# A change to a kernel

A Trainium2 kernel in raw Bass. Each change is traced through the code before it is run; then its result is given, and at the end why.

## The inputs

From the reference program:

~~~python
D_MODEL = 1024
BATCH = 1
SEQ = 1024
DEPTH = 1
HEAD_DIM = 64
SSM_WIDTH = 3 * D_MODEL // 8
FFT_WIDTH = D_MODEL // 4
ATT_WIDTH = D_MODEL - SSM_WIDTH - FFT_WIDTH
SSM_GROUP = 16
SSM_GROUPS = SSM_WIDTH // SSM_GROUP
SSM_STATE = 64
FFT_HEADS = FFT_WIDTH // HEAD_DIM
N_Q_HEADS = ATT_WIDTH // HEAD_DIM
N_KV_HEADS = 2
GQA_GROUP = N_Q_HEADS // N_KV_HEADS
KV_WIDTH = N_KV_HEADS * HEAD_DIM
IN_WIDTH = SSM_WIDTH + FFT_WIDTH + ATT_WIDTH + 2 * KV_WIDTH
WINDOW = 128
BLOCK = 128
KV_SPAN = 3 * BLOCK
D_FF = ((8 * D_MODEL // 3 + 255) // 256) * 256
DT_MIN = 1e-3
DT_MAX = 1e-1
RMS_EPS = 1e-6
NEG_INF = -1e30
PLE_DIM = 256
A_Q_HEADS = 8
A_KV_HEADS = 2
A_GROUP = A_Q_HEADS // A_KV_HEADS
A_WINDOW = 128
B_HEADS = 8
B_PATTERNS = ((128, 1), (512, 4), (2048, 16))
N_HEADS_TOTAL = A_Q_HEADS + B_HEADS
A_Q = A_Q_HEADS * HEAD_DIM
A_KV = A_KV_HEADS * HEAD_DIM
B_W = B_HEADS * HEAD_DIM
D_IN = A_Q + 2 * A_KV + 3 * B_W
D_MIX = A_Q + B_W
D_FF_2 = 2816
NUM_BUCKETS = 32
def setup_inputs(seed=0):
    out = dict(first_inputs(seed))
    for name, value in second_inputs(seed + 1).items():
        if name != "x":
            out[name + "_2"] = value
    return out
def setup_inputs(seed=0):
    import zlib
    import numpy as np
    out = dict(_drawn_inputs(seed))
    spreads = {}
    factors = {'b_ada': 2.981,
     'lam_re': 64.0,
     'log_dt': 24.352,
     'conv_b': 8.0,
     'ffn1_post_g_2': 3.534,
     'sinks_2': 8.0,
     'ffn2_pre_g_2': 3.091,
     'ffn2_post_g_2': 4.49,
     'ple_pre_g_2': 23.616,
     'lam_im': 8.0,
     'b_re': 8.0,
     'b_im': 8.0,
     'c_re': 8.0,
     'c_im': 8.0,
     'ple_post_g_2': 3.883}
    for name, (base, spread) in spreads.items():
        noise = np.random.default_rng([zlib.crc32(name.encode()), seed]).standard_normal(out[name].shape)
        drawn = base * np.exp(spread * noise) if base else spread * noise
        out[name] = __import__('jax').numpy.asarray(drawn.astype(out[name].dtype))
    for name, factor in factors.items():
        out[name] = (out[name] * factor).astype(out[name].dtype)
    return out
~~~

## The kernel

This version passes the check below. Parts that the changes do not touch are left out, as marked.

~~~python
import itertools
from contextlib import ExitStack
import concourse.bass as bass
from concourse import mybir
F32, F32R = mybir.dt.float32, mybir.dt.float32r
ACT, ALU, AX = mybir.ActivationFunctionType, mybir.AluOpType, mybir.AxisListType
P = 128
KB = 1024
SBUF0 = 16512
SEQ, D, HD = 1024, 1024, 64
KT = D // P
TT = SEQ // P
FF = 2816
FT = FF // P
# ... lines 15 to 21 left out
W_B, W_A = 1152, 384
ds = bass.ds
def repeat(e, n, u, body):
    turns = n // u
    if turns > 1:
        with e.Fori(0, turns) as i:
            for j in range(u):
                body(i * u + j, j, i)
    else:
        for j in range(turns * u):
            body(j, j, 0)
    for j in range(turns * u, n):
        body(j, j % u, j // u)
# ... lines 35 to 60 left out
def build(nc, t, out, last=6):
    ctx = ExitStack()
    with ctx:
# ... lines 64 to 66 left out
        def S(name):
            if name not in sems:
                sems[name] = ctx.enter_context(nc.semaphore(name))
            return sems[name]
# ... lines 71 to 103 left out
        aT = at("aT", [P, 2, FT, 512], F32, 0)
# ... lines 105 to 134 left out
        G_UP = [seg("up0", "pair", cols(t["w_up"]), FT)]
        G_DN = [[seg("dn0", "rows", rows(t["w_down"][0]), FT // 2) for _ in range(2)]]
        G_UP += [seg("up1", "pair", cols(t["ffn1_w_gu_2"]), FT)]
        G_DN += [[seg("dn1", "rows", rows(t["ffn1_w_down_2"][0]), FT // 2) for _ in range(2)]]
        G_Z2 = seg("z2", "cols", cols(t["w_in_2"]), 9)
        G_OUT2 = [seg("out2", "rows", rows(t["w_out_2"][0]), 4) for _ in range(2)]
        G_UP += [seg("up2", "pair", cols(t["ffn2_w_gu_2"]), FT)]
        G_DN += [[seg("dn2", "rows", rows(t["ffn2_w_down_2"][0]), FT // 2) for _ in range(2)]]
# ... lines 143 to 169 left out
        def stream_load(e, first, end):
            for _, kind, ap, n, g0 in segs:
                lo, hi = max(first, g0), min(end, g0 + n)
                if lo < hi:
                    repeat(e, hi - lo, NBUF, lambda i, j, turn: load_chunk(
                        e, kind, ap, i + (lo - g0), i + lo, (lo + j) % NBUF))
        def stream_split(e, first, end):
            def body(i, j, turn, g0, n, both=True):
                b = (g0 + j) % NBUF
                if both:
                    wait_alone(e, S(f"w_loaded{b}"), turn * 32 + 32 * ((g0 + j) // NBUF + 1), S("idc"))
# ... lines 181 to 187 left out
            if first <= G_DFT < end:
                stream_split(e, first, G_DFT)
                repeat(e, min(end, G_GLU) - G_DFT, NBUF, lambda i, j, turn: body(i, j, turn, G_DFT, 2048, False))
# ... lines 191 to 195 left out
            if first < end:
                repeat(e, end - first, NBUF, lambda i, j, turn: body(i, j, turn, first, 2048))
# ... lines 198 to 696 left out
        def down_pe(e, p):
            for grp in range(2):
                g0 = NG_G[p][grp]
                s0 = DN_S[p] + grp * 11
                def chunk(g, m, j0, first, end):
                    b = (s0 + j0) % 3
                    e.wait_ge(S("a_split"), s0 + 1 + m)
                    lhs = lambda kk, i: (a_hi[b][:, kk, i * P:(i + 1) * P], a_lo[b][:, kk, i * P:(i + 1) * P])
                    rows_chunk_pe(e, g, (g0 + j0) % NBUF, lhs, ("n_tmp", p * 8) if grp else ("f_out", freed), first, end, p)
                freed = [1 + FT * (F_OF[p] + 1)] * 2 + [2 + FT * (F_OF[p] + 1)] * 2
                chunk(g0, 0, 0, True, False)
                repeat(e, 9, 3, lambda i, j, turn: chunk(i + (g0 + 1), i + 1, 1 + j, False, False))
                chunk(g0 + 10, 10, 10, False, True)
        DN_S = {1: 0, 2: 22, 4: 44}
        def split_a(e, p, grp, m, j0, act):
            s0 = DN_S[p] + grp * 11
            b = (s0 + j0) % 3
            src = aT[:, grp].rearrange("p (m k) n -> p m k n", k=2)[:, ds(m, 1), :, :].rearrange("p o k n -> p (o k) n")
            if act:
                g = NG_G[p][grp] + m
                wait_alone(e, S("w_used"), g - 2, S("idc"))
                e.activation(a_hi[b][:], src, ACT.Copy).then_inc(S("a_hi"), 1)
            else:
                e.wait_ge(S("a_hi"), s0 + 1 + m)
                e.tensor_tensor(a_lo[b][:], src, a_hi[b][:].bitcast(F32), ALU.subtract).then_inc(S("a_split"), 1)
        def down_act(e, p):
            post_load_act(e, p)
            e.wait_ge(S("f_out"), 2 + FT * (F_OF[p] + 1))
            repeat(e, 9, 3, lambda i, j, turn: split_a(e, p, 0, i + 2, 2 + j, True))
            for m in range(2):
                split_a(e, p, 1, m, m, True)
            post_load1_act(e, p)
            for T in range(4):
                post_sq_act(e, p, T)
            split_a(e, p, 1, 2, 2, True)
            for T in range(4):
                post_store_act(e, p, T)
                norm_sq_act(e, p + 1, T)
            split_a(e, p, 1, 3, 3, True)
            split_a(e, p, 1, 4, 4, True)
            for T in (0, 2):
                norm_scale_act(e, p + 1, T)
            repeat(e, 6, 3, lambda i, j, turn: split_a(e, p, 1, i + 5, 5 + j, True))
            e.wait_ge(S("a_split"), DN_S[p] + 22)
            tail_act(e, p)
        def down_dve(e, p):
            repeat(e, 9, 3, lambda i, j, turn: split_a(e, p, 0, i + 2, 2 + j, False))
            for m in range(2):
                split_a(e, p, 1, m, m, False)
            for T in range(4):
                post_dve(e, p, T)
            split_a(e, p, 1, 2, 2, False)
            for T in range(4):
                norm_r_dve(e, p + 1, T)
            split_a(e, p, 1, 3, 3, False)
            split_a(e, p, 1, 4, 4, False)
            e.wait_ge(S("m_r"), (p + 1) * 8 + 4)
            for T in (1, 3):
                norm_scale_dve(e, p + 1, T)
            repeat(e, 6, 3, lambda i, j, turn: split_a(e, p, 1, i + 5, 5 + j, False))
            tail_dve(e, p)
        F_OF = {1: 0, 2: 1, 4: 2}
        P_OF = (1, 2, 4)
        def tail_act(e, p):
            post_sq_act(e, p, 4)
            post_sq_act(e, p, 5)
            norm_out_act(e, p + 1, 0)
            for T in (4, 5):
                post_store_act(e, p, T)
                norm_sq_act(e, p + 1, T)
            post_sq_act(e, p, 6)
            post_sq_act(e, p, 7)
            if p == 4:
                ple_turned_act(e)
            for T in (6, 7):
                post_store_act(e, p, T)
                norm_sq_act(e, p + 1, T)
            for T in (4, 6):
                norm_scale_act(e, p + 1, T)
            norm_out_act(e, p + 1, 1)
        def tail_dve(e, p):
            post_dve(e, p, 4)
            post_dve(e, p, 5)
            norm_out_dve(e, p + 1, 0)
            post_dve(e, p, 6)
            post_dve(e, p, 7)
            if p == 4:
                ple_turned_dve(e)
            for T in range(4, 8):
                norm_r_dve(e, p + 1, T)
            e.wait_ge(S("m_r"), (p + 1) * 8 + TT)
            for T in (5, 7):
                norm_scale_dve(e, p + 1, T)
# ... lines 790 to 797 stand in the diff
            for T in range(4):
                post_store_act(e, p, T)
                norm_sq_act(e, p + 1, T)
            for T in (0, 2):
                norm_scale_act(e, p + 1, T)
            tail_act(e, p)
        def out_dve(e, p):
            for T in range(4):
                post_dve(e, p, T)
            for T in range(4):
                norm_r_dve(e, p + 1, T)
            e.wait_ge(S("m_r"), (p + 1) * 8 + 4)
            for T in (1, 3):
                norm_scale_dve(e, p + 1, T)
            tail_dve(e, p)
        def up_part(e, i, b, o, halves):
            wh, wl = w_view(b, "cols", "hi"), w_view(b, "cols", "lo")
            for m in range(2):
                for k in range(KT):
                    mm = three(e, [PS[:, o + 2 * m + h, :] for h in halves],
                               (wh[:, k, m * P:(m + 1) * P], wl[:, k, m * P:(m + 1) * P]),
                               [pair_of(k, h) for h in halves], k == 0, k == KT - 1)
            return mm
        def up_pe(e, f):
            g0, n = G_UP[f], NORM_OF[f]
            def part(u):
                b, m = (g0 + u // 2) % NBUF, u % 2
                wh, wl = w_view(b, "cols", "hi"), w_view(b, "cols", "lo")
                return lambda k: (wh[:, k, m * P:(m + 1) * P], wl[:, k, m * P:(m + 1) * P])
            first_pe(e, n, [(g0 + u // 2, part(u), "w_used" if u % 2 else None) for u in range(4)])
            def chunk(i, j, turn):
                e.wait_ge(S("w_split"), i + (g0 + 3))
                e.wait_ge(S("f_out"), i + (3 + FT * f))
                up_part(e, i, (g0 + 2 + j) % NBUF, 4 * (j % 2), [0, 1]).then_inc(S("w_used"), 1)
            repeat(e, FT - 2, 6, chunk)
        NORM_OF = [1, 2, 4]
        def up_act(e, f):
            for h in range(2):
                e.wait_ge(S(f"x_st{h}"), 64 * NORM_OF[f])
            def chunk(i, j, turn):
                o = 4 * (j % 2)
                gate, val = PSr[:, o * 512:(o + 2) * 512], PSr[:, (o + 2) * 512:(o + 4) * 512]
                e.wait_ge(S("w_used"), i + (G_UP[f] + 1))
                if isinstance(i, int) and i == FT - 1:
                    for m in range(2):
                        split_a(e, P_OF[f], 0, m, m, True)
                wait_alone(e, S("f_out"), i + (2 + FT * f), S("idc"))
                if f:
                    e.activation(act1[:], gate, ACT.Silu).then_inc(S("f_act"), 1)
                    return
                one = lambda c: vec[:, ds(i + c, 1)]
                e.activation(act1[:], gate, ACT.Identity, scale=one(VC["conv_w"] + 2 * FT), bias=one(VC["conv_b"]))\
                 .then_inc(S("f_act"), 1)
                e.activation(aT[:, :, ds(i, 1), :].rearrange("p h o n -> p h (o n)"), val.rearrange("p (h n) -> p h n", h=2), ACT.Identity,
                             scale=one(VC["conv_w"] + 3 * FT), bias=one(VC["conv_b"] + FT)).then_inc(S("f_act"), 1)
                e.wait_ge(S("f_tap"), i * 6 + 2)
                e.activation(act1[:], act1[:], ACT.Gelu_apprx_tanh).then_inc(S("f_gelu"), 1)
            repeat(e, FT, 6, chunk)
        def up_dve(e, f):
            def chunk(i, j, turn):
                o = 4 * (j % 2)
                gate, val = PSr[:, o * 512:(o + 2) * 512], PSr[:, (o + 2) * 512:(o + 4) * 512]
                a = aT[:, :, ds(i, 1), :].rearrange("p h o n -> p h (o n)")
                both = lambda v: v.rearrange("p (h n) -> p h n", h=2)
                last_one = isinstance(i, int) and i == FT - 1
                if last_one:
                    split_a(e, P_OF[f], 0, 0, 0, False)
                if f:
                    e.wait_ge(S("f_act"), i + (2 * FT + 1 + FT * (f - 1)))
                    e.tensor_tensor(a, both(act1[:]), both(val), ALU.mult).then_inc(S("f_out"), 1)
                    if last_one:
                        split_a(e, P_OF[f], 0, 1, 1, False)
                    return
                one = lambda tap, c: vec[:, ds(i + (VC["conv_w"] + (2 * tap + c) * FT), 1)]
                tap = lambda dst, src, w: e.scalar_tensor_tensor(dst, src, w, dst, ALU.mult, ALU.add).then_inc(S("f_tap"), 1)
                e.wait_ge(S("f_act"), i * 2 + 1)
                tap(act1[:, 1:], gate[:, 0:SEQ - 1], one(0, 0))
                e.wait_ge(S("f_tap"), i * 6 + 1)
                tap(act1[:, 0:SEQ - 1], gate[:, 1:], one(2, 0))
                e.wait_ge(S("f_act"), i * 2 + 2)
                tap(a[:, 0, 1:], val[:, 0:511], one(0, 1))
                tap(a[:, 1, :], val[:, 511:SEQ - 1], one(0, 1))
                e.wait_ge(S("f_tap"), i * 6 + 4)
                tap(a[:, 0, :], val[:, 1:513], one(2, 1))
                tap(a[:, 1, 0:511], val[:, 513:], one(2, 1))
                if last_one:
                    split_a(e, P_OF[f], 0, 1, 1, False)
                e.wait_ge(S("f_gelu"), i + 1)
                e.wait_ge(S("f_tap"), i * 6 + 6)
                e.tensor_tensor(a, both(act1[:]), a, ALU.mult).then_inc(S("f_out"), 1)
            repeat(e, FT, 6, chunk)
        u_nat = at("u_nat", [P, CH, SSM_W], F32, 32 * KB)
        fT = at("fT", [P, 2, SEQ], F32, 52 * KB)
        zh = [at(f"zh{i}", [P, SEQ], F32R, i * 4 * KB) for i in range(2)]
        zl = [at(f"zl{i}", [P, SEQ], F32R, 8 * KB + i * 4 * KB) for i in range(2)]
        zv = at("zv", [P, SEQ], F32, 16 * KB)
        vbias = at("vbias", [P, 640], F32, 20 * KB)
        Z1 = [(0, "u", 0, P, 0, 0, 0), (0, "u", P, P, 0, 0, 1), (1, "u", 0, P, 0, 0, 2), (1, "f", P, P, 0, 0, 0),
              (2, "f", 0, P, 0, 0, 1), (2, "q", P, P, 0, 0, 0), (3, "q", 0, P, 0, 0, 1), (3, "m", 0, P, 0, 0, 2),
              (3, "q", P, P, 0, 0, 2), (4, "p", 0, P, 0, 0, 0), (4, "k", 0, P, 0, 0, 3), (4, "m", 0, P, 0, 0, 3),
              (4, "p", 0, P, 0, 0, 1), (4, "t", 0, P, 0, 8, 0), (4, "t", 0, P, 0, 8, 1), (4, "v", P, P, 0, 8, 0),
              (4, "t", 0, P, 0, 8, 2), (4, "m", 0, P, 0, 0, 4)]
        u_tr = at("u_tr", [P, 3, SEQ], F32, 16 * KB)
        Z2 = [(0, "q", 0, P, 0, 0, 0), (0, "q", P, P, 0, 0, 1), (1, "q", 0, P, 0, 0, 2), (1, "q", P, P, 0, 0, 3),
              (2, "k", 0, P, 0, 0, 4), (2, "v", P, P, 0, 8, 0)]
        Z2 += [(3 + r // 2, "q" if r < 4 else "k", r % 2 * P, P, 0, 0, 5 + r) for r in range(8)]
        Z2 += [(7 + c, "v", 0, 256, 4 * h, 4, P + 256 * c) for c in range(2) for h in range(2)]
        ZS = [(Z1, G_Z1), (Z2, G_Z2)]
        Z_TO_DRAM = [[w for w, s in enumerate(slots) if s[1] in "qkv"] for slots, _ in ZS]
        def z_slots(z):
            slots, _ = ZS[z]
            own = [[w for w, s in enumerate(slots_) if s[1] not in "mp"] for slots_, _ in ZS]
            last = lambda k, w: max(x for x in own[k] if ZS[k][0][x][0] == ZS[k][0][w][0]) == w
            inner = sum(not last(k, w) for k in range(z) for w in own[k])
            kept = sum(len(Z_TO_DRAM[k]) for k in range(z))
            for w, s in enumerate(slots):
                end = s[1] not in "mp" and last(z, w)
                yield w, s, end, inner, kept
                inner += s[1] not in "mp" and not end
                kept += s[1] in "qkv"
        def z_count(z, w, kinds):
            return sum(1 for k, s in enumerate(ZS[z][0]) if k < w and s[1] in kinds)
        def z_freed(e, z, w):
            kind = ZS[z][0][w][1]
            if kind in "uft":
                e.wait_ge(S("z_uf"), z_count(z, w + 1, "uft"))
            elif kind == "m":
                e.wait_ge(S("mod_v"), 1 + z_count(z, w + 1, "m"))
            elif kind == "p":
                e.wait_ge(S("pw_ev"), z_count(z, w + 1, "p") + 1)
            elif z and kind == "v":
                e.wait_ge(S("z_vs"), z_count(z, w + 1, "v"))
            else:
                e.wait_ge(S("z_lo"), z_count(z, w + 1, "qkv") + (len(Z_TO_DRAM[0]) if z else 0))
        def z_all_freed(e, z):
            for w in range(len(ZS[z][0]) - 4, len(ZS[z][0])):
                z_freed(e, z, w)
        def z_pe(e, z):
            slots, g0 = ZS[z]
            n = 0 if z == 0 else 3
            def part(c, c0, width):
# ... lines 939 to 1158 left out
        def ssm_turns(e, body):
            body(0, 0, 0)
            body(1, 1, 0)
            repeat(e, TURNS - 2, 2, lambda i, j, turn: body(i + 2, j, turn))
        def ssm_act(e):
            e.wait_ge(S("ff_y2"), 4)
            e.dma_start(drow[:], t["d_skip"][0].partition_broadcast(P)).then_inc(S("ss_ld"), 16)
            def turn_(i, j, turn):
# ... lines 1167 to 1210 left out
        def ssm_sp(e):
            def turn_(i, j, turn):
# ... lines 1213 to 1232 left out
        def ssm_pool(e):
# ... lines 1234 to 1245 left out
            def turn_(i, j, turn):
# ... lines 1247 to 1270 left out
        def ssm_pe(e):
            e.wait_ge(S("ff_y2"), 4)
            def turn_(i, j, turn):
# ... lines 1274 to 1333 left out
        def ssm_dve(e):
# ... lines 1335 to 1341 left out
            def turn_(i, j, turn):
# ... lines 1343 to 1382 left out
            for m in range(3):
                e.wait_ge(S("ss_yh"), 2 * m + 2)
                for hf in range(2):
                    e.tensor_tensor(LO(m, hf), yT[:, m, hf * 512:hf * 512 + 512], HI(m, hf).bitcast(F32), ALU.subtract).then_inc(S("ss_yl"), 1)
            e.wait_ge(S("w_used"), G_GLU + 1)
            for m in range(3):
                e.wait_ge(S("gl_s"), m + 1)
                e.tensor_tensor(yT[:, m, :], yT[:, m, :], sig[:, m, :], ALU.mult).then_inc(S("gl_y"), 1)
                e.wait_ge(S("gl_h"), 2 * m + 2)
                for hf in range(2):
                    e.tensor_tensor(LO(m, hf), yT[:, m, hf * 512:hf * 512 + 512], HI(m, hf).bitcast(F32), ALU.subtract).then_inc(S("gl_l"), 1)
        class Head:
            def __init__(self, q_row, k_row, k_ver, v_col, v_ver, row, slot, half, tab, off, width, keys, sink):
                self.q_row, self.k_row, self.k_ver, self.v_col, self.v_ver = q_row, k_row, k_ver, v_col, v_ver
                self.row, self.slot, self.half, self.tab, self.off, self.width = row, slot, half, tab, off, width
                self.keys, self.sink = keys, sink
        class Att:
            def __init__(self, name, z, heads, h0, ch0, width):
                self.name, self.z, self.heads, self.h0, self.ch0 = name, z, heads, h0, ch0
                self.n = len(heads) * TT
                self.qs = 512 if width <= 512 else 1024
                self.units, self.chunks = [], []
                for m in range(self.n):
                    k0, k1 = heads[m // TT].keys(m % TT)
                    q = []
                    for c in range(k0, k1, 4):
                        q.append((len(self.chunks) + len(q), c, min(c + 4, k1)))
                    self.units.append((heads[m // TT], m % TT, k0, k1, q))
                    self.chunks += q
            def unit_end(self, m):
                return self.ch0 + (self.units[m][4][-1][0] + 1 if m >= 0 else 0)
            def group(self, g):
                us = self.units[4 * g:4 * g + 4]
                return us, min(u[2] for u in us), max(u[3] for u in us)
            def last_unit(self, key, ver):
                return max(i for i, h in enumerate(self.heads) if (h.k_ver if key == "k" else h.v_ver) == ver) * TT + TT
        near2 = lambda b: (max(b - 1, 0), min(b + 2, TT))
        near1 = lambda b: (max(b - 1, 0), b + 1)
        causal = lambda b: (0, b + 1)
        att_bi = Att("bi", 0, [Head(h * HD, 384 + h // 3 * HD, h // 3, 0, 0, h // 3 * HD, 5 + h // 2, h % 2, h, P, 3 * P, near2, h)
                               for h in range(6)], 0, 0, 384)
        att_ab = Att("ab", 1, [Head(h * HD, 512 + h // 4 * HD, h // 4, 0, 0, h // 4 * HD, h // 2, h % 2, h, P, 2 * P, near1, 6 + h)
                               for h in range(8)] +
                     [Head(640 + h * HD, 1152 + h * HD, 2 + h, P + h // 2 * P, 1 + h // 2, h % 2 * HD, 4 + h // 2, h % 2, 8 + h,
                           896, SEQ, causal, None) for h in range(8)], 6, len(att_bi.chunks), 1024)
        SCR = R2 + (G_OUT1[0] + 2) % NBUF * 16 * KB
        assert (G_OUT2[0] + 2) % NBUF == (G_OUT1[0] + 2) % NBUF
        class AttMem:
            def __init__(self, s, ph, pl, kbs, q2, kh, kl, tab, v, pr):
                w = 1024 if s.qs == 1024 else 384
                self.ph = at(f"ph_{s.name}", [P, kbs, 512], F32R, ph)
                self.pl = at(f"pl_{s.name}", [P, kbs, 512], F32R, pl)
                self.q2 = [at(f"q2_{s.name}{i}", [P, SEQ], F32R, o) for i, o in enumerate(q2)]
                self.kk = [[at(f"{n}_{s.name}{i}", [P, SEQ], F32R, o) for n, o in (("k2h", kh[i]), ("k2l", kl[i]))] for i in range(2)]
                self.tab = [at(f"tab_{s.name}{i}", [P, w], F32, o) for i, o in enumerate(tab)]
                self.v = [[at(f"{n}_{s.name}{i}", [P, TT, P], F32R, o + k * 4 * KB) for k, n in enumerate(("vvh", "vvl"))]
                          for i, o in enumerate(v)]
                self.pr = [at(f"pr_{s.name}{i}", [P, w], F32, o) for i, o in enumerate((*pr, SCR))]
                self.rr = [at(f"rr_{s.name}{i}", [P, 512], F32, SCR + 4 * KB + i * 2 * KB) for i in range(2)]
                self.t = [at(f"t_{s.name}{i}", [P, 2, 512], F32, SCR + 8 * KB + i * 4 * KB) for i in range(2)]
        k_ = lambda *v: [int(x * KB) for x in v]
        mem_bi = AttMem(att_bi, 44 * KB, 0, 5, k_(24, 28), k_(32, 18), k_(36, 40), k_(57, 58.5), k_(10), k_(54, 55.5))
        mem_ab = AttMem(att_ab, 0, 16 * KB, 8, k_(32, 36), k_(40, 44), k_(48, 52), k_(56, 60), k_(64, 72), k_(80, 84))
        sk = at("sk", [P, 14], F32, R3 + 7328)
        ast = at("ast", [P, 4, 8], F32, R3 + 7392)
        NM, DEN, ES, RD = range(4)
        oh_b = at("oh_b", [BUCKETS + 1, W_B], F32, 60 * KB)
        oh_a = at("oh_a", [BUCKETS + 1, W_A], F32, 60 * KB + 4608)
        relb = at("relb", [BUCKETS, 16], F32, 66 * KB)
        relb1 = at("relb1", [BUCKETS + 1, 16], F32, 66 * KB + 512)
        tst = [at("tst_a", [16, W_A], F32, 74 * KB + 512), at("tst_b", [16, W_B], F32, 76 * KB)]
        PIECES = [(0, 0, W_A)] + [(1, c, min(c + 512, W_B)) for c in range(0, W_B, 512)]
        def tab_pe(e, q):
            k, c, c1 = PIECES[q]
            if q == 0:
                e.wait_ge(S("rb"), 2)
            wait(e, S("tb_ev"), q - 1)
            e.matmul(PS[0:16, 2 + q % 2, 0:c1 - c], relb1[:], (oh_b if k else oh_a)[:, c:c1], start=True, stop=True)\
             .then_inc(S("tb_mm"), 1)
        def tab_act(e, q):
# ... lines 1463 to 1470 stand in the diff
                e.dma_start(tabd[r, :, 0:w], tst[k][r, :].unsqueeze(1).to_broadcast([8, P, w])).then_inc(S("tb_st"), 16)
        def tab_dve(e):
            e.wait_ge(S("oh_ld"), 48)
            e.memset(relb1[BUCKETS:BUCKETS + 1, :], 1.0).then_inc(S("rb"), 1)
            e.tensor_copy(relb1[0:BUCKETS, :], relb[:]).then_inc(S("rb"), 1)
        def att_load_q(e, s, a, h):
            d = s.heads[h]
            sem = S(f"at_q_{s.name}{h % 2}")
            if h >= 2:
                e.wait_ge(S("at_s"), s.h0 * TT + (h - 1) * TT)
            for i in range(2):
                e.dma_start(a.q2[h % 2][i * HD:(i + 1) * HD, :].bitcast(F32), qkd[i][d.q_row:d.q_row + HD, :]).then_inc(sem, 16)
            if s is att_bi:
                tab = t["bias1"][d.tab]
            else:
                tab = bass.AP(tensor=tabd.tensor, offset=127 + d.tab * P * W_B, ap=[[W_B - 1, P], [1, d.width]])
            e.dma_start(a.tab[h % 2][:, 0:d.width], tab).then_inc(sem, 16)
        def att_load_k(e, s, a, h):
            d = s.heads[h]
            if h and s.heads[h - 1].k_ver == d.k_ver:
                return
            if d.k_ver >= 2:
                e.wait_ge(S("at_s"), s.h0 * TT + s.last_unit("k", d.k_ver - 2))
            for i in range(2):
                for r in range(2):
                    e.dma_start(a.kk[d.k_ver % 2][i][r * HD:(r + 1) * HD, :].bitcast(F32), qkd[i][d.k_row:d.k_row + HD, :])\
                     .then_inc(S(f"at_k_{s.name}{d.k_ver % 2}"), 16)
        def att_load_v(e, s, a, h):
            d = s.heads[h]
            if h and s.heads[h - 1].v_ver == d.v_ver:
                return
            if d.v_ver >= 2:
                e.wait_ge(S("at_pv"), s.h0 * 2 + s.last_unit("v", d.v_ver - 2) // 4)
            for i in range(2):
                e.dma_start(a.v[d.v_ver % 2][i][:].bitcast(F32), vd[i][:, :, d.v_col:d.v_col + P]).then_inc(S(f"at_v_{s.name}{d.v_ver % 2}"), 16)
        def att_sp(e, s, a):
            for par in range(2):
                e.wait_ge(S(f"z_st{par}"), z_stores(s.z, par))
            if s.z == 0:
                e.wait_ge(S("ss_yt"), 6)
                for h in range(2):
                    att_load_k(e, s, a, 0) if h == 0 else None
                    att_load_q(e, s, a, h)
                e.dma_start(oh_b[:], t["oh_b"]).then_inc(S("oh_ld"), 16)
                e.dma_start(oh_a[:], t["oh_a"]).then_inc(S("oh_ld"), 16)
                e.dma_start(relb[:], t["rel_bias_2"]).then_inc(S("oh_ld"), 16)
                e.wait_ge(S("gl_l"), 6)
                e.wait_ge(S("gl_h"), 6)
                att_load_v(e, s, a, 0)
                for h in range(2, len(s.heads)):
                    att_load_k(e, s, a, h)
                    att_load_q(e, s, a, h)
                return
            for h in range(2, len(s.heads)):
                att_load_k(e, s, a, h)
                att_load_q(e, s, a, h)
                att_load_v(e, s, a, h)
        def att_first_sp(e, s, a):
            e.wait_ge(S("tb_st"), 32)
            e.wait_ge(S("x_st1"), 64 * 3)
            q0 = len(Z_TO_DRAM[0])
            for q in (q0, q0 + 4):
                e.wait_ge(S(f"z_st{q % 2}"), 32 * (q // 2 + 1))
            att_load_k(e, s, a, 0)
            att_load_q(e, s, a, 0)
            att_load_q(e, s, a, 1)
            e.wait_ge(S(f"z_st{(q0 + 5) % 2}"), 32 * ((q0 + 5) // 2 + 1))
            att_load_v(e, s, a, 0)
        def att_pe(e, s, a):
            if s.z == 0:
                e.wait_ge(S("ss_ye"), 6)
            else:
                z_all_freed(e, 1)
            n, g_ = s.h0 * TT, s.h0 * 2
            def scores(m):
                d, b, k0, k1, _ = s.units[m]
                h = m // TT
                if b == 0:
                    e.wait_ge(S(f"at_q_{s.name}{h % 2}"), 48 * (h // 2 + 1))
                    e.wait_ge(S(f"at_k_{s.name}{d.k_ver % 2}"), 64 * (d.k_ver // 2 + 1))
# ... lines 1551 to 1592 left out
            for m in range(s.n):
# ... lines 1594 to 1601 left out
                if s is att_bi and 4 <= m < 4 + len(PIECES):
                    tab_pe(e, m - 4)
        def att_act(e, s, a):
# ... lines 1605 to 1638 left out
            for m in range(s.n):
# ... lines 1640 to 1649 left out
                if s is att_bi and 4 <= m < 4 + len(PIECES):
# ... lines 1651 to 1751 left out
                    if k < 3:
                        e.wait_ge(S("gate_rdy"), grp * 3 + k + 1)
                    else:
                        e.wait_ge(S("w_used"), G_PLE[grp] + 4)
                    if grp:
                        e.wait_ge(S("n_y"), 8 + k + 1)
                    e.activation(gs[:, k, :], ys(k), ACT.Sigmoid).then_inc(S("gs"), 1)
                for k in range(4):
                    post_sq_act(e, 5, grp * 4 + k)
                    post_store_act(e, 5, grp * 4 + k)
        def ple_dve(e):
            for T in range(TT):
                post_dve(e, 5, T)
        with nc.Block() as block:
            @block.sync
            def _(e):
                prep_sp(e)
                late_sp(e, 0, 2)
                stream_load(e, NBUF, G_DFT)
                late_sp(e, 2, 10)
                stream_load(e, G_DFT, G_DFT + 1)
                late_sp(e, 10, 18)
                stream_load(e, G_DFT + 1, G_DFT + 2)
                late_sp(e, 18, 26)
                stream_load(e, G_DFT + 2, G_DFT + 4)
                late_sp(e, 26, 32)
                stream_load(e, G_DFT + 4, G_OUT1[0] + 2)
                ssm_sp(e)
                att_sp(e, att_bi, mem_bi)
                e.wait_ge(S("at_yl"), 6)
                stream_load(e, G_OUT1[0] + 2, G_Z2 + 9)
                att_first_sp(e, att_ab, mem_ab)
                stream_load(e, G_Z2 + 9, G_OUT2[0] + 2)
                att_sp(e, att_ab, mem_ab)
                e.wait_ge(S("at_yl"), 22)
                stream_load(e, G_OUT2[0] + 2, G_DN[2][1] + NBUF)
                ple_sp(e)
                stream_load(e, G_DN[2][1] + NBUF, g_end)
                for h in range(2):
                    e.wait_ge(S(f"x_st{h}"), 64 * last)
            @block.gpsimd
            def _(e):
                prep_pool(e)
                stream_split(e, 0, G_GLU)
                ssm_pool(e)
                stream_split(e, G_GLU, G_OUT1[0] + 2)
                att_pool(e, att_bi, mem_bi)
                stream_split(e, G_OUT1[0] + 2, G_OUT2[0] + 2)
                att_pool(e, att_ab, mem_ab)
                stream_split(e, G_OUT2[0] + 2, g_end)
            @block.tensor
            def _(e):
                prep_pe(e)
                z_pe(e, 0)
                fft_pe(e)
                ssm_pe(e)
                att_pe(e, att_bi, mem_bi)
                out_pe(e, 0)
                for f, p in ((0, 1), (1, 2)):
                    up_pe(e, f)
                    down_pe(e, p)
                z_pe(e, 1)
                att_pe(e, att_ab, mem_ab)
                out_pe(e, 3)
                up_pe(e, 2)
                down_pe(e, 4)
                ple_pe(e)
            @block.scalar
            def _(e):
                prep_act(e)
                prep_exp_act(e)
                norm_out_act(e, 0, 0)
                norm_out_act(e, 0, 1)
                fft_loads(e)
                z_act(e, 0)
                fft_act(e)
                prep_act_end(e)
                ssm_act(e)
                e.wait_ge(S("sk_ld"), 32)
                att_act(e, att_bi, mem_bi)
# ... lines 1832 to 1837 stand in the diff
                    z_act(e, 1)
                    att_act(e, att_ab, mem_ab)
                    out_act(e, 3)
                if last > 4:
                    up_act(e, 2)
                    down_act(e, 4)
                if last > 5:
                    ple_act(e)
            @block.vector
            def _(e):
                prep_dve(e)
                norm_out_dve(e, 0, 0)
                norm_out_dve(e, 0, 1)
                chain_dve(e)
                late_dve(e, 2)
                z_dve(e, 0)
                fft_dve(e)
                ssm_dve(e)
                att_dve(e, att_bi, mem_bi)
                out_dve(e, 0)
                for f, p in ((0, 1), (1, 2)):
                    if last > p:
                        up_dve(e, f)
                        down_dve(e, p)
                if last > 3:
                    z_dve(e, 1)
                    att_dve(e, att_ab, mem_ab)
                    out_dve(e, 3)
                if last > 4:
                    up_dve(e, 2)
                    down_dve(e, 4)
                if last > 5:
                    ple_dve(e)
def constants():
    import math
    import numpy as np
    f = np.float32
    n = np.arange(SEQ)
    ang = 2 * np.pi * (np.outer(n, n) % SEQ) / SEQ
    dft = np.stack([np.cos(ang).reshape(TT, P, SEQ), -np.sin(ang).reshape(TT, P, SEQ)], 1).reshape(2 * SEQ, SEQ)
    h = np.arange(HD)
    angh = 2 * np.pi * (np.outer(h, h) % HD) / HD
    head = np.zeros((P, 2, P))
    for a in range(2):
        s = slice(a * HD, (a + 1) * HD)
        head[s, 0, s], head[s, 1, s] = np.cos(angh), np.sin(angh)
    dist = np.abs(np.arange(P)[:, None] + P - np.arange(3 * P)[None, :])
    slopes = np.exp2(f(-8.0) * np.arange(1, 7, dtype=f) / f(6))
    bias1 = f(8) * np.where(dist <= P, -slopes[:, None, None] * dist.astype(f), f(NEG))
    def one_hot(first, width, count):
        d = first - np.arange(width)
        nf = np.maximum(d, 1).astype(f)
        large = 16 + (np.log(nf / f(16)) / f(math.log(2048 / 16)) * f(16)).astype(np.int32)
        bucket = np.where(d < 16, np.maximum(d, 0), np.minimum(large, BUCKETS - 1))
        oh = np.zeros((BUCKETS + 1, width), f)
        oh[bucket, np.arange(width)] = 1
        c = count(d) * (d >= 0)
        oh[BUCKETS] = np.where(c > 0, np.log(np.maximum(c, 1)), NEG)
        return oh
    oh_a = one_hot(255, W_A, lambda d: d <= 127)
    oh_b = one_hot(1023, W_B, lambda d: (d <= 128) * 1 + (d % 4 == 0) * (d <= 512) + (d % 16 == 0) * (d <= 2048))
    return {"dft": dft.astype(f), "dft_head": head.astype(f), "bias1": bias1.astype(f), "oh_a": oh_a, "oh_b": oh_b}
def kernel(**inputs):
    import numpy as np
    import concourse.bacc as _bacc
    from concourse.bass_utils import run_bass_kernel_spmd
    arrays = {k: np.ascontiguousarray(v) for k, v in inputs.items()}
    arrays.update(constants())
    nc = _bacc.Bacc("TRN2", target_bir_lowering=False, num_devices=1)
    t = {k: nc.dram_tensor(k, v.shape, F32, kind="ExternalInput").ap() for k, v in arrays.items()}
    out = nc.dram_tensor("out", (1, SEQ, D), F32, kind="ExternalOutput").ap()
    build(nc, t, out)
    nc.compile()
    r = run_bass_kernel_spmd(nc, [arrays], core_ids=[0])
    return r.results[0]["out"]
~~~

## The check

Each version is built for the chip and then run in the instruction-level simulator with its race detector on. The run must end, and the outputs must be finite and agree with the reference within bounds. A version can fail by a data race, a semaphore race, a deadlock, NaN or inf, wrong values, a read of memory that it has not written, or a refusal by the build. The simulator fills memory that was never written with NaN and refuses most reads of bytes that still belong to an earlier tile.

## Change 1, to the kernel above

~~~diff
--- before.py
+++ after.py
@@ -790,8 +790,6 @@
             norm_out_dve(e, p + 1, 1)
         def out_act(e, p):
             e.wait_ge(S("at_yl"), 6 if p == 0 else 22)
-            if p == 0:
-                e.wait_ge(S("tb_st"), 32)
             post_load_act(e, p)
             for T in range(4):
                 post_sq_act(e, p, T)
@@ -1463,8 +1461,7 @@
             k, c, c1 = PIECES[q]
             e.wait_ge(S("tb_mm"), q + 1)
             e.activation(tst[k][:, c:c1], PS[0:16, 2 + q % 2, 0:c1 - c], ACT.Copy, scale=8.0).then_inc(S("tb_ev"), 1)
-            if q + 1 < len(PIECES):
-                return
+        def tab_store_act(e):
             e.wait_ge(S("tb_ev"), len(PIECES))
             for k, w in enumerate((W_A, W_B)):
                 r = slice(8 * k, 8 * k + 8)
@@ -1832,6 +1829,8 @@
                 out_act(e, 0)
                 for f, p in ((0, 1), (1, 2)):
                     if last > p:
+                        if f == 0:
+                            tab_store_act(e)
                         up_act(e, f)
                         down_act(e, p)
                 if last > 3:
~~~

### Trace

1. The hunks in order.
   - Hunk 1: `out_act` loses `e.wait_ge(S("tb_st"), 32)` for p == 0.
   - Hunk 2: `tab_act` now ends after its PSUM evacuation into `tst`. The tail (wait `tb_ev`, two DMAs from `tst` to `tabd`, each +16 on `tb_st`) becomes `tab_store_act`.
   - Hunk 3: `tab_store_act` is called on the scalar engine after `out_act(e, 0)`, just before `up_act(e, 0)`.

2. Hunk 2, the counts. `PIECES` holds (0, 0, 384) and (1, 0, 512), (1, 512, 1024), (1, 1024, 1152), so 4 pieces. `tab_act` q = 0..3 still waits `tb_mm` for q + 1 and adds 1 to `tb_ev`, so `tb_ev` reaches 4. `tab_pe` waits `tb_ev` with q - 1, as before. `tab_store_act` waits `tb_ev` for 4, a value the same engine reached during `att_act`. The wait covers completion of the four activations before the DMAs are issued. The loop still runs k = 0, 1 with r = 0:8 and 8:16, so `tb_st` still ends at 32.

3. Does the delay make a cycle? The one remaining printed wait on `tb_st` is in `att_first_sp`: `e.wait_ge(S("tb_st"), 32)`, on sync. Before it, sync runs `stream_load(e, G_OUT1[0] + 2, G_Z2 + 9)`, which covers the weights for the rest of out1, up0, dn0, up1, dn1 and z2. The scalar engine reaches `tab_store_act` after `out_act(e, 0)`, which needs only out1 weights, the first two up0 chunks and attention results. Sync then needs `x_st1` at 192, much later than the store. No cycle appears, and the readers of `tabd` (`att_load_q` for `att_ab`) still follow the wait.

4. Where does `tst` live, and how long must it last? `tst_a` is [16, 384] F32 at 74 KB + 512: 1536 bytes per partition, covering 74.5 to 76 KB. `tst_b` is [16, 1152] F32 at 76 KB: 4608 bytes, covering 76 to 80.5 KB. Both are on partitions 0 to 15. Their life used to end at the `tb_st` wait at the start of `out_act(e, 0)`; now it runs through all of that phase and until the DMAs have read them.
   Whether the post or norm buffers of the out phase cover 74.5 to 80.5 KB is decided by allocations left out, so that part stays open.

5. What else shares those bytes in printed code? `aT = at("aT", [P, 2, FT, 512], F32, 0)` takes 2 × 22 × 512 × 4 = 90112 bytes, 0 to 88 KB, by the same `at` offsets. Half h, row i starts at h × 44 KB + i × 2 KB. For h = 1:
   - i = 0: 44 to 46 KB, clear of `tst`.
   - i = 15: 74 to 76 KB, covers all of `tst_a`.
   - i = 16, 17: 76 to 80 KB, in `tst_b`.
   - i = 18: 80 to 82 KB, covers the end of `tst_b`.
   - i = 21: 86 to 88 KB, clear.

6. Who writes `aT` next after the store is issued? `up_act(e, 0)` with f = 0 takes the branch `e.activation(aT[:, :, ds(i, 1), :]...)`, all 128 partitions, both halves. `repeat(e, 22, 6, chunk)` gives three turns (i = 0..17) and then 18..21. Turn 2, j = 3 is i = 15. `up_dve` then adds taps to the same row and multiplies into it.

7. Does a wait order the DMA's read before that write? The scalar chunk's waits are `x_st0`/`x_st1` at 64 on entry, `w_used` for i + G_UP[0] + 1, `f_out` for i + 2 through `wait_alone`, and `f_tap` for 6i + 2. At i = 15 these concern matmul chunks, DVE results and x stores; none is incremented by the table DMAs. `tb_st` is incremented only by those DMAs, and hunk 1 removed the scalar engine's wait on it.
   Could sync pass the ordering on through weight loads? Its `tb_st` wait comes after loads up to G_Z2 + 9, so every up0 weight is issued before it. That route gives nothing.

8. Does issuing both from the scalar queue suffice? The Trainium skill's DMA page says the data is known to have moved only when the full semaphore increment arrives; the SDMA engines run on their own after the issue. An activation behind a `dma_start` on one queue is therefore not held until the DMA has read `tst`. The source is also re-read by `to_broadcast([8, P, w])`, 128 copies of 8 rows, which makes it a sizeable transfer. Time spent in fifteen earlier chunks makes an actual overlap less likely, but it is not an ordering.

9. Weighing: counts and progress hold, and `tabd` readers stay guarded. The write of `aT[:, 1, 15..18]` against the DMA reads of `tst_a` and `tst_b` is an unordered write-after-read on partitions 0 to 15, present on every schedule for a detector that follows waits. If hidden out-phase buffers also cover `tst`, stale or wrong tables would come on top, but that is unseen. The forecast is a data race, reported in the first feed-forward up phase at i = 15.

Verdict before the run: it fails with a data race (chance of passing: 5 in 100).

### Result

The version failed with a data race.

~~~text
RaceCondition: Single-core race (core 0)
WRITE(aT_73) without proper synchronization with prior op READ(tst_a_233) that updates tb_st to 16, but this WRITE only waited on tb_st >= 0. The prior op is SDMA packets on HWDGE queue of Activation (qActDynamicHW) engines 0,1,2,3,4,5,6,7 (#48 on engine 0).
Prior Instruction I-15381 : ACT DMACopy wait:S[tb_ev]>=4 out=[dt.float32@tabd_set:[[1152, 1024], [1, 1], [1, 384]]] in=[dt.float32@tst_a_233_set:[[384, 8], [0, 128], [1, 384]]] queue=qActDynamicHW mode=Copy oob_is_err=True cce_op=AluOpType.bypass single_packet=False ant_dge_precooked=False  update:S[tb_st]+=16
Current Instruction I-15567 : ACT Activation out=[dt.float32@aT_73_set:R[Activation_tmp_15565][[22528, 128], [11264, 2], [1, 512]]] in=[dt.float32@PS_set+3072:[[4096, 128], [1, 1024]], dt.float32@vec_60_set:R[Activation_tmp_15553][[384, 128], [1, 1]], dt.float32@vec_60_set:R[Activation_tmp_15559][[384, 128], [1, 1]], 0] func=ActivationFunctionType.Identity  update:S[f_act]++1
~~~

## Trying a fix

Steps 5 to 8 found it: `WRITE(aT_73)` is the `ACT.Identity` activation of `up_act`, and `READ(tst_a_233)` is the `tabd` store, whose `tb_st` reaches 16. It waited on `tb_st >= 0`. Both stores need a wait for 32 before row 15; the fourth chunk's position supplies it.

~~~diff
--- before.py
+++ after.py
@@ -836,4 +836,6 @@
                 o = 4 * (j % 2)
                 gate, val = PSr[:, o * 512:(o + 2) * 512], PSr[:, (o + 2) * 512:(o + 4) * 512]
+                if f == 0 and j == 3:
+                    e.wait_ge(S("tb_st"), 32)
                 e.wait_ge(S("w_used"), i + (G_UP[f] + 1))
                 if isinstance(i, int) and i == FT - 1:
~~~

The wait first runs at i = 3, whose `aT` rows lie below `tst_a`, and holds rows 15 to 18 behind both stores. `up_dve` follows through `f_act`. `tb_st` ends at 32 and depends only on DMAs already issued by scalar, so repeating the wait each turn cannot block. The remaining risk is a left-out buffer of the out phase that covers `tst` and spoils the tables; the message shows no such conflict. Chance of passing: 85 in 100.

The patched version passed the check.

The run confirms that a `tb_st` wait in `up_act` closes the reported race; the patched version was not run on a chip. It cures the fault and keeps the late store, but adds more order than needed: the wait first stands at i = 3, while row 15 is the first to touch `tst_a`, so the overlap of the store with chunks 3 to 14 is given up. The waits at i = 9, 15 and 21 repeat a count already reached.

## Why change 1 failed

The deciding rule comes from the Trainium skill's page on DMA: only the full increment shows that a DMA has finished, and issue on the same queue does not. Before the change, the scalar engine's wait for both stores at the start of `out_act(e, 0)` protected these lines, since it stood ahead of every later write of `aT`.

On a chip nothing orders the pair either, so tables could be corrupted, but fifteen chunks of matmuls come first, and the reads likely finish in that time.

The trace in hindsight. Steps 5 to 8 decided it, and they hold: they placed `tst_a` under row 15 of the second half of `aT`, found no wait before the write, and denied that queue order suffices. Step 4 left open whether hidden out-phase buffers cover `tst`, and step 9 carried that as a possible second fault. The patched version leaves the store after `out_act(e, 0)` and passes, so the check reports no such fault. Step 3's finding of no cycle agrees with that run, which keeps the late store.

To carry over. When a DMA that reads a staging tile is moved, or its completion wait is moved or dropped, list every buffer whose address range overlaps that tile. Order the first write to the shared bytes of each after a wait for the DMA's full count, made on the writing engine or on one whose later signal the writer waits for.
